# A change to a kernel

A Trainium2 kernel in raw Bass. Each change is traced through the code before it is run; then its result is given, and at the end why.

## The inputs

From the reference program:

~~~python
D_MODEL = 1024
BATCH = 1
SEQ = 256
DEPTH = 2
GRID_W = 64
CTX_LEN = 256
NA_HEADS = 8
NA_HEAD_DIM = 64
NA_WIDTH = NA_HEADS * NA_HEAD_DIM
NA_KR_MAX = 8
NA_KC = 16
SC_WIDTH = D_MODEL - NA_WIDTH
SC_CONV_W = 3
IN_WIDTH = 3 * NA_WIDTH + 3 * SC_WIDTH
CONF_CONV_W = 31
N_EXPERTS = 16
N_GROUPS = 4
EXPERTS_PER_GROUP = N_EXPERTS // N_GROUPS
TOP_K = 2
EXPERT_FF = 512
N_EVEN = (DEPTH + 1) // 2
N_ODD = DEPTH // 2
EPS = 1e-6
kernel_name = "hybrid_natten_shortconv_conformer_grouped_moe_dit"
SPLITS = [NA_WIDTH, 2 * NA_WIDTH, 3 * NA_WIDTH, 3 * NA_WIDTH + SC_WIDTH, 3 * NA_WIDTH + 2 * SC_WIDTH]
_drawn_inputs = setup_inputs
def setup_inputs(seed: int = 0) -> dict:
    key = jax.random.key(seed)
    ks = iter(jax.random.split(key, 32))
    nrm = lambda shape, s: jax.random.normal(next(ks), shape, jnp.float32) * s
    d = D_MODEL
    return {
        "x": nrm((BATCH, SEQ, d), 1.0),
        "c": nrm((BATCH, d), 1.0),
        "ctx": nrm((BATCH, CTX_LEN, d), 1.0),
        "c_ctx": nrm((d,), 1.0),
        "norm1_g": 1.0 + nrm((DEPTH, d), 0.02),
        "norm2_g": 1.0 + nrm((DEPTH, d), 0.02),
        "w_mod": nrm((DEPTH, d, 6 * d), 0.5 * d ** -0.5),
        "b_mod": nrm((DEPTH, 6 * d), 0.02),
        "na_w_in": nrm((N_EVEN, d, IN_WIDTH), d ** -0.5),
        "na_rpb": nrm((N_EVEN, NA_HEADS, 2 * NA_KR_MAX - 1, 2 * NA_KC - 1), 0.02),
        "sc_conv_w": nrm((N_EVEN, SC_CONV_W, SC_WIDTH), SC_CONV_W ** -0.5),
        "ab_w_out": nrm((N_EVEN, d, d), d ** -0.5),
        "cf_pw1_w": nrm((N_ODD, d, 2 * d), d ** -0.5),
        "cf_pw1_b": nrm((N_ODD, 2 * d), 0.02),
        "cf_dw_w": nrm((N_ODD, CONF_CONV_W, d), CONF_CONV_W ** -0.5),
        "cf_dw_b": nrm((N_ODD, d), 0.02),
        "cf_ln_g": 1.0 + nrm((N_ODD, d), 0.02),
        "cf_ln_b": nrm((N_ODD, d), 0.02),
        "cf_pw2_w": nrm((N_ODD, d, d), d ** -0.5),
        "cf_pw2_b": nrm((N_ODD, d), 0.02),
        "router_w": nrm((d, N_EXPERTS), d ** -0.5),
        "router_b": nrm((N_EXPERTS,), 0.01),
        "moe_w1": nrm((DEPTH, N_EXPERTS, d, EXPERT_FF), d ** -0.5),
        "moe_w3": nrm((DEPTH, N_EXPERTS, d, EXPERT_FF), d ** -0.5),
        "moe_w2": nrm((DEPTH, N_EXPERTS, EXPERT_FF, d), EXPERT_FF ** -0.5),
        "final_g": 1.0 + nrm((d,), 0.02),
    }
def setup_inputs(seed=0):
    import zlib
    import numpy as np
    out = dict(_drawn_inputs(seed))
    spreads = {}
    factors = {'na_rpb': 64.0,
     'cf_pw1_b': 5.407,
     'cf_ln_g': 16.992,
     'cf_ln_b': 7.218,
     'cf_pw2_b': 13.894,
     'final_g': 8.093}
    for name, (base, spread) in spreads.items():
        noise = np.random.default_rng([zlib.crc32(name.encode()), seed]).standard_normal(out[name].shape)
        drawn = base * np.exp(spread * noise) if base else spread * noise
        out[name] = __import__('jax').numpy.asarray(drawn.astype(out[name].dtype))
    for name, factor in factors.items():
        out[name] = (out[name] * factor).astype(out[name].dtype)
    return out
~~~

## The kernel

This version passes the check below. Parts that the changes do not touch are left out, as marked.

~~~python
from contextlib import ExitStack
import concourse.bass as bass
from concourse import mybir
F32 = mybir.dt.float32
F32R = mybir.dt.float32r
I32 = mybir.dt.int32
ALU = mybir.AluOpType
ACT = mybir.ActivationFunctionType
AX = mybir.AxisListType
P = 128
D = 1024
KC = D // P
# ... lines 13 to 18 left out
HEADS = 8
DH = 64
# ... lines 21 to 27 left out
PER_GROUP = EXPERTS // GROUPS
FF = 512
FC = FF // P
# ... lines 31 to 34 left out
UNIT = 1024
RAW = 8
SPL = 6
BLOCK = 256
DENSE = 2
# ... lines 40 to 45 stand in the diff
C_SLOT = C_ROW + TILES * P
C_MASK = C_SLOT + TILES
# ... lines 48 to 50 left out
C_STACK = C_OFF + PER_GROUP ** 2
C_TOK = C_STACK + QUAD
C_N = C_TOK + NT
R_C, R_CC, R_G, R_B, R_CONV, R_PW1, R_DWB, R_LNG, R_LNB = 0, 8, 16, 24, 40, 52, 68, 76, 84
R_N = 92
R_EARLY = R_CONV
# ... lines 57 to 60 left out
BA, BB, BC, BY, BT, BX = (0, 2), (1, 3), 3, 4, 6, 7
# ... lines 62 to 68 left out
def first_stream():
    out = []
    def mod(v):
        out.extend(("mod", v, k) for k in range(KC))
# ... lines 73 to 79 stand in the diff
            w(name, c0, width)
# ... lines 81 to 87 stand in the diff
        out.extend(m)
    mod(0)
# ... lines 90 to 101 stand in the diff
        pw1.extend(("w", "pw1", c, h) for h in range(DENSE))
        pw1.extend(("w", "pw1", D + c, h) for h in range(DENSE))
        pw2.extend(("w", "pw2", c, h) for h in range(DENSE))
    mod = lambda v: [("mod", v, k) for k in range(KC)]
    return mod(8) + pw1 + pw2[:SPL] + mod(9) + mod(10) + pw2[SPL:] + mod(11)
FIRST = first_stream()
SECOND = second_stream()
SECOND_U = len(FIRST) + GROUPS * W_GROUP
MOD_AT = [base + i for base, stream in ((0, FIRST), (SECOND_U, SECOND)) for i, u in enumerate(stream) if by_tensor(u)]
def tensor_count(u):
    return sum(m <= u for m in MOD_AT)
def done_count(u):
    return u + 1 - tensor_count(u)
W_IN = sum(u[0] == "w" and u[1] == "in" for u in FIRST)
W_FIRST = sum(u[0] == "w" for u in FIRST)
# ... lines 117 to 120 left out
SECOND_AT = [SECOND_U + i for i, u in enumerate(SECOND) if not by_tensor(u)]
assert W_GROUP % RAW == 0 and W_GROUP % SPL == 0
PER = {
# ... lines 124 to 147 left out
class Turn:
    def __init__(self, L, g, sems, spill=None, spill_raw=None, after=None):
        self.L, self.g, self.sems, self.spill, self.spill_raw, self.after = L, g, sems, spill, spill_raw, after or {}
    def wait(self, eng, name, k):
        if name in self.after:
            eng.wait_ge(self.sems[name], self.after[name] + k)
            return
        per, base = (f(self.L) for f in PER[name])
        if self.spill is None:
            eng.wait_ge(self.sems[name], self.g * per + (base + k))
        elif k <= 0:
            eng.wait_ge(self.sems[name], GROUPS * per + base + k)
        else:
            eng.wait_ge(self.spill[name], k)
    def sem(self, name):
        return (self.sems if self.spill is None else self.spill)[name]
    def loaded(self, eng, j):
        u = MOE_U[self.L] + j
        if self.spill is None:
            eng.wait_ge(self.sems["raw_in"][u % RAW], self.g * (16 * W_GROUP // RAW) + 16 * (u // RAW + 1))
        else:
            eng.wait_ge(self.spill_raw[u % RAW], 16 * (j // RAW + 1))
    def loaded_sem(self, j):
        u = MOE_U[self.L] + j
        return (self.sems["raw_in"] if self.spill is None else self.spill_raw)[u % RAW]
def program(nc, x, c, ctx, c_ctx, norm1_g, norm2_g, w_mod, b_mod, na_w_in, na_rpb, sc_conv_w, ab_w_out,
            cf_pw1_w, cf_pw1_b, cf_dw_w, cf_dw_b, cf_ln_g, cf_ln_b, cf_pw2_w, cf_pw2_b, router_w, router_b,
            moe_w1, moe_w3, moe_w2, final_g, consts, bias_scratch, mod_scratch, tok_scratch0, tok_scratch1, y_scratch0, y_scratch1, out):
    with ExitStack() as stack:
        def sb(name, shape, dt=F32):
            return stack.enter_context(nc.sbuf_tensor(name, shape, dt))
        def sem(name):
            return stack.enter_context(nc.semaphore(name))
        raw = sb("raw", [P, RAW, UNIT])
# ... lines 182 to 193 left out
        ones = sb("ones", [P, P])
# ... lines 195 to 201 left out
        pair = sb("pair", [P, KC, QUAD])
# ... lines 203 to 205 left out
        def at(name, shape, kb, dt=F32, base=None):
            n = 4
            for s in shape[1:]:
                n *= s
            where = (arena if base is None else base) + int(kb * 1024)
            assert base is not None or int(kb * 1024) + n <= room, (name, kb, room)
            return nc.alloc_sbuf_tensor_at(name, shape, dt, offset=where)
        hThi = at("hThi", [P, 2, KC, SEQ], 0, F32R)
        hTlo = at("hTlo", [P, 2, KC, SEQ], 16, F32R)
        hx = at("hx", [P, NT, D], 32)
# ... lines 216 to 227 stand in the diff
        klo = at("klo", [P, 4, SEQ + CTX], 24, F32R)
        qhi = at("qhi", [P, 4, SEQ], 48, F32R)
# ... lines 230 to 236 left out
        bias = at("bias", [P, HEADS, NT, SEQ], 2 * D * 4 / 1024, base=mods_at)
# ... lines 238 to 243 left out
        xglo = at("xglo", [P, KC, P], 20, F32R)
        silu = at("silu", [P, 2, FF], 24)
# ... lines 246 to 251 stand in the diff
        pick = at("pick", [P, NT, PICKS * P], 8)
        spread_of = at("spread_of", [P, PER_GROUP, SEQ], 46, F32R)
# ... lines 254 to 290 left out
        ps = stack.enter_context(nc.psum_tensor("ps", [P, 8, HALF], F32))
# ... lines 292 to 299 left out
        raw_in = [sem(f"raw_in{i}") for i in range(RAW)]
        w_rounded = sem("w_rounded")
        unit_done = sem("unit_done")
        tensor_unit = sem("tensor_unit")
        w_used = sem("w_used")
# ... lines 305 to 310 stand in the diff
        ones_set = sem("ones_set")
        rows_T = sem("rows_T")
# ... lines 313 to 321 left out
        early_rest = sem("early_rest")
# ... lines 323 to 329 left out
        proj = sem("proj")
        proj_taken = sem("proj_taken")
# ... lines 332 to 337 left out
        rpb_out = sem("rpb_out")
        bias_in = [sem(f"bias_in{h}") for h in range(HEADS)]
# ... lines 340 to 371 left out
        hidT_rounded = sem("hidT_rounded")
# ... lines 373 to 395 left out
        spill_raw = [sem(f"spill_raw_in{i}") for i in range(RAW)]
        sems = {"w_rounded": w_rounded, "w_used": w_used, "unit_done": unit_done, "xg_rounded": xg_rounded,
                "xg_rest": xg_rest, "silu_set": silu_set, "hid_set": hid_set, "hid_T": hid_T,
                "hidT_rounded": hidT_rounded, "hidT_rest": hidT_rest, "y_scaled": y_scaled, "y_rounded": y_rounded,
                "y_rest": y_rest, "scattered": scattered, "x_added": x_added, "raw_in": raw_in,
# ... lines 401 to 404 left out
        def wide_turn(i):
            return Turn(1, GROUPS - 1 + i, sems, after={n: v + i * ONE_WIDE[n] for n, v in AFTER_LOOP.items()})
# ... lines 407 to 412 left out
        def dense(tile, n, h=None):
# ... lines 414 to 419 stand in the diff
            which, value = TILE_END[n]
# ... lines 421 to 423 left out
        def _(eng):
            def free(u):
                if u >= RAW:
                    last = u - RAW
                    if last in MOD_AT:
                        eng.wait_ge(tensor_unit, tensor_count(last))
                    else:
                        eng.wait_ge(unit_done, done_count(last))
            def load_dense(stream, u0):
                for i, unit in enumerate(stream):
                    u = u0 + i
                    free(u)
                    if unit[0] == "mod":
                        _, v, k = unit
                        layer, v = divmod(v, 6)
                        eng.dma_start(raw[:, u % RAW, :], w_mod[layer, k * P:(k + 1) * P, v * D:(v + 1) * D]) \
                           .then_inc(raw_in[u % RAW], 16)
                    else:
                        _, name, c0, h = unit
                        eng.dma_start(dense(raw, u), w_dram[name][:, 4 * h:4 * h + 4, c0:c0 + BLOCK]) \
                           .then_inc(raw_in[u % RAW], 16)
            order = expert_order()
            def load_turn(tn, first):
                for j in range(W_GROUP):
                    slot = (MOE_U[tn.L] + j) % RAW
                    tn.wait(eng, "unit_done", j - RAW + 1)
                    if j < RAW and MOE_U[tn.L] + j - RAW in MOD_AT:
                        eng.wait_ge(tensor_unit, tensor_count(MOE_U[tn.L] + j - RAW))
# ... lines 452 to 465 left out
            def load_spill():
# ... lines 467 to 469 left out
                with eng.If(over > 0):
                    tn = spill_turn()
                    load_turn(tn, group * PER_GROUP)
                    tn.wait(eng, "unit_done", W_GROUP)
# ... lines 474 to 476 left out
            def load_ordered():
# ... lines 478 to 483 left out
                with eng.If(over > 0):
                    tn = wide_turn(1)
                    load_turn(tn, first)
                    tn.wait(eng, "unit_done", W_GROUP)
# ... lines 488 to 496 left out
            def replicate(ch):
# ... lines 498 to 500 left out
                for s in range(SHIFTS // 2):
                    for g in range(SHIFTS):
                        eng.dma_start(urep[s * QUAD:(s + 1) * QUAD, ch % 3, g, :],
                                      uT[g * QUAD:(g + 1) * QUAD, ch, s:s + REP]).then_inc(rep_in[ch % 3], 16)
# ... lines 505 to 516 left out
        def _(eng):
# ... lines 518 to 653 left out
        def _(eng):
            A = nc.scalar
            def round_dense(u, n):
                eng.wait_ge(raw_in[u % RAW], 16 * (u // RAW + 1))
                if n >= SPL:
                    eng.wait_ge(w_used, n - SPL + 1)
                A.copy(whi[:, n % SPL, :], raw[:, u % RAW, :]).then_inc(w_rounded, 1)
            def round_turn(tn, j):
                tn.loaded(eng, j)
                tn.wait(eng, "w_used", j - SPL + 1)
                A.copy(whi[:, (MOE_W[tn.L] + j) % SPL, :], raw[:, (MOE_U[tn.L] + j) % RAW, :]).then_inc(tn.sem("w_rounded"), 1)
# ... lines 665 to 688 left out
            A.copy(cols[:, 16:R_EARLY], ps[:, 4, 16:R_EARLY]).then_inc(cols_set, 1)
            first_row = lambda r: r - R_EARLY
            for r, n, src in ((R_CONV, 12, sc_conv_w[0].rearrange("t (k p) -> (t k) p", p=P)),
# ... lines 692 to 695 left out
                eng.dma_start(stage[first_row(r):first_row(r) + n, :], src).then_inc(rows_in, 16)
            table(ACT.Sqrt)
            eng.wait_ge(tensor_unit, KC)
            A.copy(early_rows[:, 0, :], ps[:, 0, 0:QW]).then_inc(rows_copied, 1)
            eng.wait_ge(rows_T, 2)
            A.copy(cols[:, R_EARLY:R_N], ps[:, 5, 0:R_N - R_EARLY]).then_inc(cols_set, 1)
# ... lines 702 to 717 left out
            A.copy(early_rows[:, 1, :], ps[:, 1, 0:QW]).then_inc(rows_copied, 1)
# ... lines 719 to 733 left out
            for n in range(4):
                tile_done(eng, n)
                A.copy(kT[:, n, :], ps[:, n % 4, :]).then_inc(proj_taken, 1)
                if n % 2 == 1:
                    round_upto(6 + n + 1)
            for n in range(8):
                blk, tile = n // 4, n % 4
                tile_done(eng, 4 + n)
                A.copy(vv[:, tile, blk * BLOCK:(blk + 1) * BLOCK], ps[:, n % 4, 0:BLOCK]).then_inc(proj_taken, 1)
                if n % 4 == 3:
                    round_upto(10 + 2 * (blk + 1))
            eng.wait_ge(proj_taken, 4)
# ... lines 746 to 751 stand in the diff
                    round_upto(14 + n + 1)
            for n in range(4):
                tile_done(eng, 16 + n)
                A.copy(gcT[:, n, :], ps[:, n % 4, 0:SEQ]).then_inc(proj_taken, 1)
# ... lines 756 to 766 left out
            for n in range(4):
                eng.wait_ge(b_set, n + 1)
                A.copy(catHi[:, 4 + n, :], gated[:, n, :]).then_inc(b_rounded, 1)
            for n in range(1, 16 + 2):
                if 2 <= n < 16:
                    exp_of(n)
                if 1 <= n <= 16:
# ... lines 774 to 779 left out
                    A.copy(probT[:, m % 4], ps[:, m % 2, :].rearrange("p (k n) -> p k n", k=4)).then_inc(probT_set, 1)
                if n >= 2 and (n - 2) % 4 == 3:
                    hp = (n - 2) // 4
                    eng.wait_ge(attended, 2 * (hp + 1))
                    A.copy(catHi[:, hp, :], ps[:, 2 + hp % 2, 0:SEQ]).then_inc(a_rounded, 1)
            round_upto(len(dense_units))
            def gate_copy(tn):
                tn.wait(eng, "spread_T", 1)
                A.copy(gate_of[:], ps[:, BX, GATES:GATES + PER_GROUP]).then_inc(tn.sem("spread_set"), 1)
            def spread_copy(tn, a):
                tn.wait(eng, "spread_T", 2 + a)
                A.copy(spread_of[:, 2 * a:2 * a + 2, :].rearrange("p e n -> p (e n)"), ps[:, BX, :]).then_inc(tn.sem("spread_set"), 1)
            def experts(L):
# ... lines 793 to 795 left out
                for t in range(NT):
                    for a in range(2):
                        n = 8 + 8 * L + 2 * t + a
                        eng.wait_ge(h_T, n + 1)
                        A.copy(hTr[:, 4 * a:4 * a + 4, t * P:(t + 1) * P],
# ... lines 801 to 803 left out
                def silu_of(tn, e):
                    tn.wait(eng, "w_used", W13[e] + 4)
# ... lines 806 to 812 stand in the diff
                def y_round_halves(tn):
                    for a in range(2):
                        cut = slice(a * HALF, (a + 1) * HALF)
                        tn.wait(eng, "y_scaled", a + 1)
                        A.copy(yhi[:, cut], yg[:, cut]).then_inc(tn.sem("y_rounded"), 1)
                def xg_copy(done):
                    for a in range(2):
                        A.copy(xghi[:, 4 * a:4 * a + 4, :], ps[:, a, :].rearrange("p (k n) -> p k n", k=4)).then_inc(done, 1)
# ... lines 821 to 823 left out
                def turn(tn, first=HEAD, ahead=HEAD):
                    for j in range(first, W_GROUP):
# ... lines 826 to 835 stand in the diff
                        xg_round(tn.g, 1)
                def wide_xg_round(tn, i, e):
                    tn.wait(eng, "gathered", e + i)
                    for a in range(2):
                        A.copy((xghi, xg2hi)[e % 2][:, 4 * a:4 * a + 4, :],
                               ps[:, WIDE_XG[e] + a, :].rearrange("p (k n) -> p k n", k=4)).then_inc(tn.sem("xg_rounded"), 1)
                def wide_y_round(tn, e):
                    if e < PER_GROUP - 1:
                        tn.wait(eng, "y_scaled", e + 1)
                        A.copy(y_hi[e][:], yg[:]).then_inc(tn.sem("y_rounded"), 1)
                        return
                    for a in range(2):
                        cut = slice(a * HALF, (a + 1) * HALF)
                        tn.wait(eng, "y_scaled", e + 1 + a)
                        A.copy(y_hi[e][:, cut], yg[:, cut]).then_inc(tn.sem("y_rounded"), 1)
                def wide(i):
# ... lines 852 to 855 left out
                    for j in range(W_GROUP):
# ... lines 857 to 860 left out
                            y_round(Turn(L, GROUPS - 1, sems))
# ... lines 862 to 875 stand in the diff
                early = HEAD - L
# ... lines 877 to 882 left out
                A.copy(posB[:], ps[:, BT, 0:SEQ]).then_inc(route_act, 1)
# ... lines 884 to 925 left out
            A.copy(wq[:].rearrange("p k t -> p (k t)"), ps[:, 5, 0:D // QUAD * STEPS]).then_inc(cols_set, 1)
# ... lines 927 to 950 left out
            for q in range(4):
# ... lines 952 to 956 left out
                A.copy(sThi[:, 2 * q:2 * q + 2, :], sT[:, 2 * q:2 * q + 2, :]).then_inc(s_rounded, 1)
# ... lines 958 to 963 left out
        def _(eng):
# ... lines 965 to 970 left out
            def rest_dense(u, n):
                eng.wait_ge(w_rounded, n + 1)
# ... lines 973 to 987 stand in the diff
                row = mrow[:, v % 2, :]
                sums = V.tensor_tensor(row, ps[:, bank, 0:QW], bmr[:, (v - 2) % 4 if v < 6 else v - 6, :], ALU.add)
                if v in GAINS:
                    link(sums)
                    sums = V.scalar_tensor_tensor(out=row, in0=row, scalar=1.0, in1=gnr[:, GAINS.index(v), :], op0=ALU.add, op1=ALU.mult)
                sums.then_inc(mod_row, 1)
# ... lines 994 to 1019 left out
            for b in range(2):
                half = ps[:, 2, 2 * b * P:2 * (b + 1) * P].rearrange("p (h q r) -> p q h r", h=2, q=4)[:, :, :, 0:2]
# ... lines 1022 to 1029 left out
            def early_remainder(k):
                eng.wait_ge(early_h, k + 1)
                V.tensor_tensor(hTlo[:, 0, k, :], xT[0][:, k, :], hThi[:, 0, k, :], ALU.subtract).then_inc(early_rest, 1)
                eng.wait_ge(early_ctx, k + 1)
                V.tensor_tensor(hTlo[:, 1, k, :], xT[1][:, k, :], hThi[:, 1, k, :], ALU.subtract).then_inc(early_rest, 1)
# ... lines 1035 to 1045 left out
            for hp in range(4):
                eng.wait_ge(k_rounded, hp + 1)
                V.tensor_tensor(klo[:, hp, :], kT[:, hp, :], khi[:, hp, :], ALU.subtract).then_inc(k_rest, 1)
            for n in range(4):
                eng.wait_ge(proj_taken, 12 + n + 1)
                V.scalar_tensor_tensor(out=qlo[:, n, :], in0=ps[:, n % 4, 0:SEQ], scalar=float(DH) ** -0.5, in1=qhi[:, n, :],
                                       op0=ALU.mult, op1=ALU.subtract).then_inc(q_rest, 1)
# ... lines 1053 to 1137 left out
            def experts(L):
# ... lines 1139 to 1230 left out
                def rest_turn(tn, j):
                    n = MOE_W[L] + j
                    tn.wait(eng, "w_rounded", j + 1)
                    V.tensor_tensor(wlo[:, n % SPL, :], raw[:, (MOE_U[L] + j) % RAW, :], whi[:, n % SPL, :],
                                    ALU.subtract).then_inc(tn.sem("unit_done"), 1)
                def spill_remainder(tn):
                    for a in range(2):
                        tn.wait(eng, "xg_rounded", a + 1)
                        V.tensor_tensor(xglo[:, 4 * a:4 * a + 4, :], ps[:, a, :].rearrange("p (k n) -> p k n", k=4),
                                        xghi[:, 4 * a:4 * a + 4, :], ALU.subtract).then_inc(tn.sem("xg_rest"), 1)
                def y_free(g):
                    eng.wait_ge(y_put, g * 16 + (80 * L + 16))
                def y_halves(tn):
# ... lines 1244 to 1246 left out
                    for a in range(2):
                        V.tensor_tensor(yg[:, cuts[a]], ps[:, BY + a, :], g2[:, cuts[a]], ALU.mult).then_inc(tn.sem("y_scaled"), 1)
                    for a in range(2):
                        tn.wait(eng, "y_rounded", a + 1)
                        V.tensor_tensor(ylo[:, cuts[a]], yg[:, cuts[a]], yhi[:, cuts[a]], ALU.subtract).then_inc(tn.sem("y_rest"), 1)
                def xg_remainder(g, ahead=0):
                    for a in range(2):
                        eng.wait_ge(xg_rounded, g * 2 + (8 * L + 1 + a + 2 * ahead))
                        V.tensor_tensor(xglo[:, 4 * a:4 * a + 4, :], ps[:, a, :].rearrange("p (k n) -> p k n", k=4),
                                        xghi[:, 4 * a:4 * a + 4, :], ALU.subtract).then_inc(xg_rest, 1)
# ... lines 1257 to 1262 left out
                def y_remainder(tn):
                    tn.wait(eng, "y_rounded", 1)
                    V.tensor_tensor(ylo[:], yg[:], yhi[:], ALU.subtract).then_inc(tn.sem("y_rest"), 1)
                def x_add(tn, i, bank=BX):
                    t, half = i // 2, i % 2
# ... lines 1268 to 1272 left out
                def hid_mul(tn, e):
                    tn.wait(eng, "silu_set", e + 1)
                    tn.wait(eng, "w_used", W13[e] + 8)
                    if tn.after:
# ... lines 1277 to 1282 left out
                        gate = gspill[:, e:e + 1]
                    V.scalar_tensor_tensor(out=hid[:], in0=silu[:, e % 2, :], scalar=gate, in1=ps[:, BB[e % 2], :],
# ... lines 1285 to 1291 stand in the diff
                    both = rt[:, GSEL:GATE + 1].rearrange("p a t (g e) -> p (a t) g e", g=GROUPS)
                    each = pairs[:, 0, 0:4, :].rearrange("p q (g e) -> p q g e", g=GROUPS)
# ... lines 1294 to 1309 left out
                def turn(tn, first=HEAD, ahead=HEAD, prepare=False):
                    looped = tn.spill is None
                    for j in range(first, W_GROUP):
# ... lines 1313 to 1317 left out
                            if j == 5:
                                y_scale(tn)
# ... lines 1320 to 1326 stand in the diff
                            link(set_spread(cst[:, at_:at_ + 1]))
                            eng.wait_ge(y_back, 16 * (L + 1))
# ... lines 1329 to 1335 stand in the diff
                        xg_remainder(tn.g, 1)
                g2 = (g2keep[:], mods[:, 5 * D:6 * D])[L]
                mod_filled(eng, 6 * L + 5)
                def wide_xg_rest(tn, i, e):
                    for a in range(2):
                        tn.wait(eng, "xg_rounded", 2 * (e - 1 + i) + a + 1)
                        V.tensor_tensor((xglo, xg2lo)[e % 2][:, 4 * a:4 * a + 4, :],
                                        ps[:, WIDE_XG[e] + a, :].rearrange("p (k n) -> p k n", k=4),
                                        (xghi, xg2hi)[e % 2][:, 4 * a:4 * a + 4, :], ALU.subtract).then_inc(tn.sem("xg_rest"), 1)
                def wide_y_scale(tn, e):
                    tn.wait(eng, "w_used", WIDE_Y[e])
                    tn.wait(eng, "y_rest", e)
                    if e < PER_GROUP - 1:
                        V.tensor_tensor(yg[:].rearrange("p (a n) -> p a n", a=2), ps[:, WIDE_BY[e]:WIDE_BY[e] + 2, :],
                                        g2.rearrange("p (a n) -> p a n", a=2), ALU.mult).then_inc(tn.sem("y_scaled"), 1)
                        return
                    for a in range(2):
                        cut = slice(a * HALF, (a + 1) * HALF)
                        V.tensor_tensor(yg[:, cut], ps[:, WIDE_BY[e] + a, :], g2[:, cut], ALU.mult).then_inc(tn.sem("y_scaled"), 1)
                def wide_y_rest(tn, e):
                    if e < PER_GROUP - 1:
                        tn.wait(eng, "y_rounded", e + 1)
                        V.tensor_tensor(y_lo[e][:], yg[:], y_hi[e][:], ALU.subtract).then_inc(tn.sem("y_rest"), 1)
                        return
                    for a in range(2):
                        cut = slice(a * HALF, (a + 1) * HALF)
                        tn.wait(eng, "y_rounded", e + 1 + a)
                        V.tensor_tensor(y_lo[e][:, cut], yg[:, cut], y_hi[e][:, cut], ALU.subtract).then_inc(tn.sem("y_rest"), 1)
                def wide(i):
# ... lines 1365 to 1376 left out
                    for j in range(W_GROUP):
# ... lines 1378 to 1384 left out
                        for e in range(PER_GROUP):
                            if j == W13[e] + 8 + 5:
# ... lines 1387 to 1393 stand in the diff
                            if j == WIDE_Y[e] + 5:
# ... lines 1395 to 1397 left out
                        if i == 0:
                            for k in range(4):
# ... lines 1400 to 1406 stand in the diff
                    for k in range(4):
# ... lines 1408 to 1478 left out
            for t in range(NT):
                rest_second(t + 1)
                for a in range(2):
                    n = 12 + 2 * t + a
                    eng.wait_ge(hT_rounded, n - 8 + 1)
                    hi = fThi[:, 4 * a:4 * a + 4, t * P:(t + 1) * P]
                    lo = fTlo[:, 4 * a:4 * a + 4, t * P:(t + 1) * P]
                    V.tensor_tensor(lo, ps[:, 2 * t + a, :].rearrange("p (k n) -> p k n", k=4), hi, ALU.subtract).then_inc(hT_rest, 1)
# ... lines 1487 to 1524 left out
            for q in range(4):
                eng.wait_ge(s_rounded, q + 1)
                V.tensor_tensor(sTlo[:, 2 * q:2 * q + 2, :], sT[:, 2 * q:2 * q + 2, :], sThi[:, 2 * q:2 * q + 2, :],
                                ALU.subtract).then_inc(s_rest, 1)
# ... lines 1529 to 1550 left out
        def _(eng):
            T = nc.tensor
            def three(dst, lhi, llo, rhi, rlo, first, last):
                T.matmul(dst, lhi, rhi, start=first, stop=False)
                T.matmul(dst, llo, rhi, start=False, stop=False)
                return T.matmul(dst, lhi, rlo, start=False, stop=last)
            mod_units = [(base + i, unit[1], unit[2]) for base, stream in ((0, FIRST), (SECOND_U, SECOND))
                         for i, unit in enumerate(stream) if by_tensor(unit)]
            def mod_unit(bank):
                u, v, k = mod_units.pop(0)
                eng.wait_ge(raw_in[u % RAW], 16 * (u // RAW + 1))
# ... lines 1562 to 1565 left out
            def mods_before(u, most=None):
                while mod_units and mod_units[0][0] < u and most != 0:
                    v, k = mod_units[0][1:]
                    if k == 0 and v >= 4:
                        eng.wait_ge(mod_row, v - 3)
# ... lines 1571 to 1575 left out
            T.transpose(ps[:, 4, 0:R_EARLY], early[:], cst[0:R_EARLY, C_ID:C_ID + R_EARLY]).then_inc(rows_T, 1)
# ... lines 1577 to 1584 left out
            T.transpose(ps[:, 5, 0:R_N - R_EARLY], stage[:], cst[0:R_N - R_EARLY, C_ID:C_ID + R_N - R_EARLY]).then_inc(rows_T, 1)
# ... lines 1586 to 1609 left out
            w_unit = [u for u, unit in enumerate(FIRST) if unit[0] == "w"] + SECOND_AT
            def have(n):
                u = w_unit[n]
                mods_before(u)
                eng.wait_ge(unit_done, done_count(u))
            def wpart(n0, k, part, c0, width):
                tile = (whi, wlo)[part]
                return dense(tile, n0 + k // 4)[:, k % 4, c0:c0 + width]
            def finish(ins, last):
                ins.then_inc(w_used if last else proj, 1)
                nproj[0] += 1
            def xc(k, part):
# ... lines 1622 to 1630 stand in the diff
                    if width_tok > HALF // 2:
                        dst = dst.rearrange("p (a n) -> p a n", a=2)
                    for k in range(KC):
                        T.matmul(dst, wpart(n0, k, 0, m * P, P), acts(k, 0), start=(k == 0), stop=False)
                        i2 = T.matmul(dst, wpart(n0, k, 1, m * P, P), acts(k, 0), start=False, stop=False)
                        i3 = T.matmul(dst, wpart(n0, k, 0, m * P, P), acts(k, 1), start=False, stop=(k == KC - 1))
                        if m == 1 and k == 3:
                            i3.then_inc(w_used, 1)
                        if k % 4 == 1 and n0 + 4 < W_IN:
                            mods_before(w_unit[n0 + 4], 1)
                    finish(i3, m == 1)
                nw[0] += DENSE
# ... lines 1643 to 1648 stand in the diff
                    for k in range(KC):
                        T.matmul(dst, acts(k, 0, t), wpart(n0, k, 0, 0, BLOCK), start=(k == 0), stop=False)
                        T.matmul(dst, acts(k, 0, t), wpart(n0, k, 1, 0, BLOCK), start=False, stop=False)
                        i3 = T.matmul(dst, acts(k, 1, t), wpart(n0, k, 0, 0, BLOCK), start=False, stop=(k == KC - 1))
                        if i == len(tiles) - 1 and k == 3:
                            i3.then_inc(w_used, 1)
                        if n0 < W_IN and k == 1 and len(tiles) == 4:
                            mods_before(w_unit[n0 + 4], 1)
# ... lines 1657 to 1664 left out
            n0 = nw[0]
            for k in range(KC):
                if k % 4 == 0:
                    have(n0 + k // 4)
                eng.wait_ge(early_rest, 2 * (k + 1))
# ... lines 1670 to 1693 left out
            def score(n):
                hp, lo, t = n // 4, n % 2 * DH, n // 2 % 2
# ... lines 1696 to 1701 left out
            def attend(n):
# ... lines 1703 to 1706 left out
                for q in range(4):
                    for m in (n, n + 1):
                        h, lo = 2 * hp + m % 2, m % 2 * DH
# ... lines 1710 to 1779 left out
            def experts(L):
# ... lines 1781 to 1853 left out
                def scatter(tn, i, bank=None, halves=False):
                    t, half = i // 2, i % 2
# ... lines 1856 to 1871 left out
                def turn(tn, prepare=False, ahead=True):
                    looped = tn.spill is None
                    for j in range(W_GROUP):
# ... lines 1875 to 1883 left out
                        for ee in range(PER_GROUP):
                            if j == HID_T[ee]:
# ... lines 1886 to 1892 left out
                        tn.wait(eng, "unit_done", j + 1)
                        if name == "w2":
                            if q == 0:
# ... lines 1896 to 1902 stand in the diff
                            bank = (BA if name == "w1" else BB)[e % 2]
                            for k in range(2):
                                cut = slice(k * FF, (k + 1) * FF)
                                ins = three(ps[:, bank, :], xghi[:, 2 * q + k, :], xglo[:, 2 * q + k, :],
# ... lines 1907 to 1920 left out
                def wide_scatter(tn, e):
                    tn.wait(eng, "y_rest", e + 1)
                    for i in range(4):
                        t, half = i // 2, i % 2
# ... lines 1925 to 1933 left out
                def wide(i):
# ... lines 1935 to 1942 left out
                    for j in range(W_GROUP):
# ... lines 1944 to 1960 left out
                        for ee in range(PER_GROUP):
                            if j == HID_T[ee]:
# ... lines 1963 to 1969 left out
                        tn.wait(eng, "unit_done", j + 1)
                        if name == "w2":
                            if q == 0:
                                tn.wait(eng, "hidT_rest", e + 1)
                                if e:
# ... lines 1975 to 1981 stand in the diff
                                tn.wait(eng, "xg_rest", 2 * (e + i))
                            bank = (BA if name == "w1" else BB)[e % 2]
                            for k in range(2):
                                cut = slice(k * FF, (k + 1) * FF)
                                ins = three(ps[:, bank, :], (xghi, xg2hi)[e % 2][:, 2 * q + k, :], (xglo, xg2lo)[e % 2][:, 2 * q + k, :],
# ... lines 1987 to 2048 left out
            for j in range(4):
                if j == 2:
                    eng.wait_ge(mod_row, 7)
                    eng.wait_ge(cols_set, 4)
                for part_i in range(2):
                    for m in range(2):
                        dst = ps[:, 2 * j + m, part_i * SEQ:(part_i + 1) * SEQ]
                        for k in range(KC):
                            if m == 0 and k % 4 == 0:
                                if j == 0 and part_i == 0:
                                    eng.wait_ge(hT_rest, 3 + k // 4)
                                eng.wait_ge(unit_done, done_count(SECOND_AT[done_n - SECOND_W + k // 4]))
# ... lines 2061 to 2082 left out
            for b in range(4):
                eng.wait_ge(unit_done, done_count(SECOND_AT[done_n - SECOND_W + 1]))
                for t in range(NT):
# ... lines 2086 to 2088 left out
                    for k in range(KC):
                        if npj == 0 and k % 2 == 0:
                            if k:
                                mods_before(SECOND_U + SECOND.index(("mod", 11, 0)), 1)
# ... lines 2093 to 2099 left out
                        if npj == 1 and k == 3:
                            mods_before(SECOND_U + SECOND.index(("mod", 11, 0)), 1)
                    ins.then_inc(w_used if t == NT - 1 else proj, 1)
                    npj += 1
# ... lines 2104 to 2110 stand in the diff
WIDE_SPREAD = [28, 36]
GATES = 16
# ... lines 2113 to 2118 left out
WIDE_BY = [BY, BY, BY, 0]
LAST_BANKS = [2, 3, BX, BT]
GAINS = (4, 7, 10)
SUM_AFTER = {13: 2, 21: 3}
def mod_bank(v):
    return 6 + v % 2 if v < 7 else BY + v % 2
# ... lines 2125 to 2128 left out
    for per, blocks in ((2, 2), (4, 2), (2, 2), (2, 2), (2, 2), (2, 2), (2, 4), (2, 8), (2, 4)):
        for _ in range(blocks):
# ... lines 2131 to 2135 left out
                out.append(("proj", tiles))
# ... lines 2137 to 2142 left out
def shape_constants():
# ... lines 2144 to 2156 left out
    k[:, C_STACK:C_STACK + QUAD] = np.tile(np.eye(QUAD), (P // QUAD, 1))
# ... lines 2158 to 2182 left out
~~~

## The check

Each version is built for the chip and then run in the instruction-level simulator with its race detector on. The run must end, and the outputs must be finite and agree with the reference within bounds. A version can fail by a data race, a semaphore race, a deadlock, NaN or inf, wrong values, a read of memory that it has not written, or a refusal by the build. The simulator fills memory that was never written with NaN and refuses most reads of bytes that still belong to an earlier tile.

## Change 1, to the kernel above

~~~diff
--- before.py
+++ after.py
@@ -40,6 +40,7 @@
 W_EXPERT = 12
 W_GROUP = PER_GROUP * W_EXPERT
 MODS = 12
+SUMMED = range(2, 5)
 QUAD = 32
 QW = D // 4
 C_ID, C_TRI, C_ROW = 0, P, 2 * P
@@ -73,7 +74,7 @@
     def w(name, c0, width):
         for c in range(c0, c0 + width, BLOCK):
             out.extend(("w", name, c, h) for h in range(DENSE))
-    def among(name_cols, mods_, per):
+    def among(name_cols, mods_, before):
         m = [("mod", v, k) for v in mods_ for k in range(KC)]
         first = len(out)
         for name, c0, width in name_cols:
@@ -81,7 +82,7 @@
         units = out[first:]
         del out[first:]
         for i, u in enumerate(units):
-            here = int((i + 1) * per) - int(i * per)
+            here = before(i + 1) - before(i)
             out.extend(m[:here])
             del m[:here]
             out.append(u)
@@ -90,12 +91,12 @@
     mod(1)
     w("in", NA, NA)
     among([("in", 2 * NA, NA), ("in", 0, NA), ("in", 3 * NA + SC, SC), ("in", 3 * NA + 2 * SC, SC), ("in", 3 * NA, SC)],
-          range(2, 5), 1)
-    among([("out", 0, D)], (5, 6), 2)
+          SUMMED, lambda i: 3 * i if i <= 4 else 12 + 6 * (i - 4) // 7)
+    among([("out", 0, D)], (5, 6), lambda i: 2 * i)
     mod(7)
     return out
 def by_tensor(unit):
-    return unit[0] == "mod"
+    return unit[0] == "mod" and unit[1] not in SUMMED
 def second_stream():
     pw1, pw2 = [], []
     for c in range(0, D, BLOCK):
@@ -216,12 +217,13 @@
         hc = at("hc", [P, NT, D], 40)
         ctxt = at("ctxt", [P, NT, D], 52)
         early = at("early", [R_EARLY, P], 0)
-        stage = at("stage", [R_N - R_EARLY, P], 69)
+        stage = at("stage", [R_N - R_EARLY, P], 68.625)
         early_rows = at("early_rows", [P, 2, QW], 20)
         smod = at("smod", [P, 2 * KC, 2], 68.5)
         xT = (at("xT", [P, KC, SEQ], 60), at("ctxT", [P, KC, SEQ], 0, base=mods_at))
         dwsort = at("dwsort", [STEPS, SHIFTS * D], 8, base=mods_at)
-        rpbt = at("rpbt", [HEADS * 7, P], 68)
+        rpbt = at("rpbt", [HEADS * 7, P], 48)
+        mod_acc = (at("mod_acc0", [P, D], 64.25), at("mod_acc1", [P, D], 69.15625))
         kT = at("kT", [P, 4, SEQ + CTX], 32)
         vv = at("vv", [P, 4, NA], 40)
         khi = at("khi", [P, 4, SEQ + CTX], 8, F32R)
@@ -246,6 +248,8 @@
         hid = at("hid", [P, FF], 28)
         hidThi = at("hidThi", [P, FC, P], 30, F32R)
         hidTlo = at("hidTlo", [P, FC, P], 32, F32R)
+        last_hidT = (at("lastThi", [P, FC, P], 46, F32R), at("lastTlo", [P, FC, P], 48, F32R))
+        wide_hidT = (at("wideThi", [P, FC, P], 68, F32R), at("wideTlo", [P, FC, P], 70, F32R))
         yg = at("yg", [P, D], 34)
         yhi = at("yhi", [P, D], 38, F32R)
         ylo = at("ylo", [P, D], 42, F32R)
@@ -305,6 +309,7 @@
         mod_bias_in = sem("mod_bias_in")
         rows_clear = sem("rows_clear")
         mod_row = sem("mod_row")
+        mod_summed = sem("mod_summed")
         mod_out = [sem("mod_out0"), sem("mod_out1")]
         mod_in = [sem(f"mod_in{i}") for i in range(4)]
         final_in = sem("final_in")
@@ -414,6 +419,8 @@
             return tile[:, n % (RAW if tile is raw else SPL), :].rearrange("p (k n) -> p k n", k=KC // DENSE)
         def mod_filled(eng, v):
             eng.wait_ge(mod_in[v % 4], 16 * ((v + 2) // 4))
+        def hidden_T(tn, e):
+            return (hidThi, hidTlo) if e < PER_GROUP - 1 else wide_hidT if tn.after else last_hidT
         def moe_slot(tile, n):
             return tile[:, n % (RAW if tile is raw else SPL), :]
         def tile_done(eng, n):
@@ -746,6 +753,8 @@
             for hp in range(4):
                 A.copy(khi[:, hp, :], kT[:, hp, :]).then_inc(k_rounded, 1)
             for n in range(4):
+                if n == 0:
+                    eng.wait_ge(rpb_out, 16)
                 tile_done(eng, 12 + n)
                 A.mul(qhi[:, n, :], ps[:, n % 4, 0:SEQ], float(DH) ** -0.5).then_inc(proj_taken, 1)
                 if n % 2 == 1:
@@ -806,7 +815,7 @@
                     A.activation(silu[:, e % 2, :], ps[:, BA[e % 2], :], ACT.Silu).then_inc(tn.sem("silu_set"), 1)
                 def hidT_round(tn, e):
                     tn.wait(eng, "hid_T", e + 1)
-                    A.copy(hidThi[:], ps[:, BT, :].rearrange("p (k n) -> p k n", k=4)).then_inc(tn.sem("hidT_rounded"), 1)
+                    A.copy(hidden_T(tn, e)[0][:], ps[:, BT, :].rearrange("p (k n) -> p k n", k=4)).then_inc(tn.sem("hidT_rounded"), 1)
                 def y_round(tn):
                     tn.wait(eng, "y_scaled", 1)
                     A.copy(yhi[:], yg[:]).then_inc(tn.sem("y_rounded"), 1)
@@ -826,10 +835,9 @@
                         for e in range(PER_GROUP):
                             if j == W13[e] + 4 + 5:
                                 silu_of(tn, e)
-                            if j == HID_T[e] + 6:
+                            if j == HID_ROUND[e]:
                                 hidT_round(tn, e)
                         round_turn(tn, j)
-                    hidT_round(tn, PER_GROUP - 1)
                     for j in range(W_GROUP, W_GROUP + ahead):
                         round_turn(tn, j)
                     if ahead:
@@ -862,14 +870,13 @@
                         for e in range(PER_GROUP):
                             if j == W13[e] + 4 + 5:
                                 silu_of(tn, e)
-                            if j == HID_T[e] + 6:
+                            if j == HID_ROUND[e]:
                                 hidT_round(tn, e)
                             if e and j == WIDE_GATHER[e] + 4 + e // 2 * 2:
                                 wide_xg_round(tn, i, e)
                             if j == WIDE_Y[e] + 8:
                                 wide_y_round(tn, e)
                         round_turn(tn, j)
-                    hidT_round(tn, PER_GROUP - 1)
                     for e in range(2, PER_GROUP):
                         wide_y_round(tn, e)
                 start = Turn(L, 0, sems)
@@ -973,15 +980,35 @@
                 V.tensor_tensor(wlo[:, n % SPL, :], raw[:, u % RAW, :], whi[:, n % SPL, :], ALU.subtract).then_inc(unit_done, 1)
             todo = [u for u, unit in enumerate(FIRST) if not by_tensor(unit)]
             nw = [0]
+            def mod_add(u):
+                _, v, k = FIRST[u]
+                eng.wait_ge(raw_in[u % RAW], 16 * (u // RAW + 1))
+                acc = mod_acc[v % 2]
+                if u == FIRST.index(("mod", SUMMED[0], 0)):
+                    eng.wait_ge(early_rest, 2 * KC)
+                if k == 0 and v > SUMMED[1]:
+                    eng.wait_ge(mod_summed, v - SUMMED[1])
+                if k == 0:
+                    V.tensor_scalar(acc[:], raw[:, u % RAW, :], pair[:, k, 0:1], None, ALU.mult).then_inc(unit_done, 1)
+                else:
+                    eng.wait_ge(unit_done, done_count(FIRST.index(("mod", v, k - 1))))
+                    V.scalar_tensor_tensor(out=acc[:], in0=raw[:, u % RAW, :], scalar=pair[:, k, 0:1], in1=acc[:],
+                                           op0=ALU.mult, op1=ALU.add).then_inc(unit_done, 1)
             def upto(k):
                 while nw[0] < k:
+                    if FIRST[todo[0]][0] == "mod":
+                        mod_add(todo.pop(0))
+                        continue
                     rest_dense(todo.pop(0), nw[0])
                     nw[0] += 1
                     if nw[0] - 1 in SUM_AFTER:
                         mod_sum(SUM_AFTER[nw[0] - 1])
             def mod_sum(v):
                 bank = mod_bank(v)
-                eng.wait_ge(tensor_unit, KC * (v + 1))
+                if v in SUMMED:
+                    eng.wait_ge(mod_summed, v - SUMMED[0] + 1)
+                else:
+                    eng.wait_ge(tensor_unit, KC * (v + 1 - len(SUMMED)))
                 eng.wait_ge(mod_bias_in, 16 * (4 if v < 6 else 5))
                 if v >= 4:
                     eng.wait_ge(mod_out[v % 2], 16 * (v // 2 - 1))
@@ -1285,7 +1312,8 @@
                                            op0=ALU.mult, op1=ALU.mult).then_inc(tn.sem("hid_set"), 1)
                 def hidT_remainder(tn, e):
                     tn.wait(eng, "hidT_rounded", e + 1)
-                    V.tensor_tensor(hidTlo[:], ps[:, BT, :].rearrange("p (k n) -> p k n", k=4), hidThi[:], ALU.subtract) \
+                    hi, lo = hidden_T(tn, e)
+                    V.tensor_tensor(lo[:], ps[:, BT, :].rearrange("p (k n) -> p k n", k=4), hi[:], ALU.subtract) \
                      .then_inc(tn.sem("hidT_rest"), 1)
                 def wide_select():
                     RR0, RR1 = rt[:, RR, 0, :], rt[:, RR, 1, :]
@@ -1320,7 +1348,7 @@
                         for e in range(PER_GROUP):
                             if j == W13[e] + 8 + 5:
                                 hid_mul(tn, e)
-                            if j == HID_T[e] + 6:
+                            if j == HID_ROUND[e]:
                                 hidT_remainder(tn, e)
                         if looped and not ahead and j == BACK:
                             at_ = tn.g + C_SLOT
@@ -1329,7 +1357,6 @@
                             for t in range(NT):
                                 link(V.tensor_tensor(xres[:, t, :], xres[:, t, :], yback[:, t, :], ALU.add))
                         rest_turn(tn, j)
-                    hidT_remainder(tn, PER_GROUP - 1)
                     for j in range(W_GROUP, W_GROUP + ahead):
                         rest_turn(tn, j)
                     if ahead:
@@ -1387,7 +1414,7 @@
                                 if e == 0:
                                     tn.wait(eng, "spread_set", 1)
                                 hid_mul(tn, e)
-                            if j == HID_T[e] + 6:
+                            if j == HID_ROUND[e]:
                                 hidT_remainder(tn, e)
                             if e and j == WIDE_GATHER[e] + 4 + e // 2 * 2:
                                 wide_xg_rest(tn, i, e)
@@ -1400,7 +1427,6 @@
                                 if j == SCATTER[k] + 6:
                                     x_add(last, k)
                         rest_turn(tn, j)
-                    hidT_remainder(tn, PER_GROUP - 1)
                     for e in range(2, PER_GROUP):
                         wide_y_scale(tn, e)
                         wide_y_rest(tn, e)
@@ -1622,9 +1648,21 @@
                 return (hThi, hTlo)[part][:, :, k, :]
             def xonly(k, part):
                 return (hThi, hTlo)[part][:, 0, k, :]
+            to_sum = list(SUMMED)
+            def sum_mods(n):
+                while to_sum and FIRST.index(("mod", to_sum[0], KC - 1)) < w_unit[n]:
+                    v = to_sum.pop(0)
+                    eng.wait_ge(unit_done, done_count(FIRST.index(("mod", v, KC - 1))))
+                    if v >= 4:
+                        eng.wait_ge(mod_row, v - 3)
+                    for q in range(4):
+                        ins = T.matmul(ps[q * QUAD:(q + 1) * QUAD, mod_bank(v), 0:QW], ones[:, 0:QUAD],
+                                       mod_acc[v % 2][:, q * QW:(q + 1) * QW], start=True, stop=True)
+                    ins.then_inc(mod_summed, 1)
             def block_left(acts, width_tok, banks, free):
                 n0 = nw[0]
                 have(n0 + 1)
+                sum_mods(n0 + 1)
                 for m in range(2):
                     free(nproj[0])
                     dst = ps[:, banks[nproj[0] % len(banks)], 0:width_tok]
@@ -1643,6 +1681,7 @@
             def block_right(acts, tiles, banks, free):
                 n0 = nw[0]
                 have(n0 + 1)
+                sum_mods(n0 + 1)
                 for i, t in enumerate(tiles):
                     free(nproj[0])
                     dst = ps[:, banks[nproj[0] % len(banks)], 0:BLOCK]
@@ -1896,7 +1935,7 @@
                                 tn.wait(eng, "hidT_rest", e + 1)
                             for half in range(2):
                                 cut = slice(half * HALF, (half + 1) * HALF)
-                                ins = three(ps[:, BY + half, :], hidThi[:, q, :], hidTlo[:, q, :],
+                                ins = three(ps[:, BY + half, :], hidden_T(tn, e)[0][:, q, :], hidden_T(tn, e)[1][:, q, :],
                                             moe_slot(whi, n)[:, cut], moe_slot(wlo, n)[:, cut],
                                             e == 0 and q == 0, e == PER_GROUP - 1 and q == 3)
                         else:
@@ -1975,7 +2014,7 @@
                                     tn.wait(eng, "y_scaled", min(e, 2))
                             for half in range(2):
                                 cut = slice(half * HALF, (half + 1) * HALF)
-                                ins = three(ps[:, WIDE_BY[e] + half, :], hidThi[:, q, :], hidTlo[:, q, :],
+                                ins = three(ps[:, WIDE_BY[e] + half, :], hidden_T(tn, e)[0][:, q, :], hidden_T(tn, e)[1][:, q, :],
                                             moe_slot(whi, n)[:, cut], moe_slot(wlo, n)[:, cut], q == 0, q == 3)
                         else:
                             if name == "w1" and q == 0 and (e or i):
@@ -2104,7 +2143,8 @@
                 done_n += DENSE
             experts(1)
 W13 = [expert_order().index((e, "w1")) * 4 for e in range(PER_GROUP)]
-HID_T = [12, 20, 32, 44]
+HID_T = [12, 20, 32, 42]
+HID_ROUND = [18, 26, 38, 47]
 SCATTER = [10, 13, 16, 19]
 XG_AT = 2
 WIDE_PREFIX = 28
~~~

### Trace

1. The diff in order.
- `SUMMED = range(2, 5)`: mods 2 to 4 leave the TensorE path.
- `among`: `per` becomes a function `before`, so FIRST is reordered.
- `by_tensor`: changes MOD_AT, `tensor_count`, `done_count` and `todo`.
- Placement: `stage` 69 to 68.625, `rpbt` 68 to 48; new `mod_acc`, `last_hidT`, `wide_hidT`.
- New semaphore `mod_summed`; new helper `hidden_T`.
- ScalarE: wait on `rpb_out` before `qhi`; `hidT_round` at HID_ROUND, with the tail call removed.
- VectorE: `mod_add`, `upto`, `mod_sum`; `hidT_remainder` moved the same way.
- TensorE: `sum_mods` in both block functions; w2 reads `hidden_T`.
- HID_T[3] goes from 44 to 42; HID_ROUND is `[18, 26, 38, 47]`.

2. Stream order. mod 0 is u 0-7, mod 1 is 8-15, w0-w3 are 16-19. `before` gives three mods ahead of each of the next four units: mods 20-22, w4=23, mods 24-26, w5=27, 28-30, w6=31, 32-34, w7=35. Then w8=36 with none, (3,4)=37, w9=38, and so on: (3,7)=43, w12=44, (4,0)=45, w13=46, (4,1)=47, w14=48, w15=49, (4,2)=50. (4,7) precedes w21. `before(18)` is 12+84//7=24, so all 24 mods are placed, and len(FIRST) is unchanged.

3. Counts. For w7, `done_count(35)` is 36-16=20: w0-w3, twelve mods, w4-w7. VectorE increments `unit_done` in exactly this order because `todo` is FIRST filtered by `not by_tensor`. For `mod_sum(5)`, `KC * (v + 1 - len(SUMMED))` is 24, which is mods 0, 1 and 5. For v=11 it is 72, nine mods. Both agree. The PER base for `unit_done` is left out; if it used W_FIRST it would now be 24 low. `done_count` exists for this quantity, but the line itself is unseen.

4. `mod_add` operands: SBUF fp32 tensors and a [P,1] pointer scalar, all starting at partition 0, legal for VectorE. The read-after-write on `acc` is covered by `eng.wait_ge(unit_done, done_count(FIRST.index(("mod", v, k - 1))))`. The Trainium skill's VectorE page says that AWS's compiler treats a same-engine read-after-write as needing a semaphore, and a wait on one is present. For v=4, k=0, reuse of `mod_acc[0]` waits `mod_summed` 1, which TensorE raises on the last matmul that reads mod 2. Matmuls complete in order, so all four reads are over.

5. Does `raw` survive until `mod_add` reads it? Slot u%8 is reloaded only after `unit_done` reaches `done_count(u)`, and `raw_in` is waited at 16*(u//8+1). This closes for u=20 (slot 4, value 48) and u=45 (slot 5, value 96).

6. `sum_mods`. Block n0=6 has `w_unit[7]`=35 > 29, so mod 2 is summed there; mod 3 at n0=12 (43 < 46); mod 4 at n0=20. Banks are 6, 7, 6. Mod 4 waits `mod_row` 1, the evacuation of mod 2. The four matmuls write 32-partition quadrants with `start=True`; the Trainium skill's PSUM page limits clearing to the quadrants written, so they do not disturb one another. Column 0 of `pair` must carry c: early code takes two rows per quadrant (`[:, :, :, 0:2]`), consistent with c in column 0 and c_ctx in column 1. Every row of the quadrant now holds the x sum.

7. Is `ones` written before TensorE reads it? `ones_set` exists, but the writer is left out and no wait on it is printed. By block n0=6 TensorE has waited on many VectorE counts, which order a writer on VectorE; another writer stays undecided.

8. Could VectorE and TensorE wait on each other? `mod_sum(2)` follows rest w13 and needs TensorE's block 6, which needs only w7 done. `mod_add(4,0)` follows w12 and needs the same event. `mod_sum(3)` follows w21 and needs block 12. Block 20's `mod_row` 1 comes after w13. No cycle. The first `mod_add` waits `early_rest` 16, which VectorE itself raises in `early_remainder`. An `upto` beyond 4 placed before that loop would hang; those calls (1035-1045) are left out. ScalarE rounding w5 (u=27) needs only w3's remainder, so it does not force the mods earlier.

9. Early memory in KiB. `mod_acc0` is 64.25-68.25, over xT[0] (60-68). `early_rest` 16 means every VectorE read of xT[0] is done, and each followed the ScalarE rounding through `early_rounded`. `smod` is 68.5-68.625, `stage` 68.625-69.125, `mod_acc1` 69.15625-73.15625: disjoint. `rpbt` 48-48.5 lies between hc (40-48) and ctxt (52-60), and shares only with `qhi` (48-52), whose first write waits `rpb_out` 16. `room` and the other attention placements are left out.

10. Hidden transposes. Values of HID_T fit W13=[0,8,20,32]: the old ones equal W13+12. For e=3, w1/w3 are units 32-39, e=2's w2 is 40-43, e=3's w2 is 44-47. TensorE stops ahead of unit 42 for `hid_set` 4. VectorE does `hid_mul` at j=45, so it first needs rest 44, hence ScalarE round 44, hence `w_used` 39. TensorE has used 42. `silu_of` is at j=41 with `w_used` 36. No hang.

11. ScalarE at j=47 waits `hid_T` 4 before round 47, having done rounds 45 and 46 (`w_used` 40, 41). VectorE's remainder at j=47 follows rest 46. TensorE units 42 and 43 need `unit_done` 43 and 44, and unit 44 needs 45 plus `hidT_rest` 4. All are reached, and round 47 then needs `w_used` 42, already met.

12. Is the BT bank free at j=42? e=2's w2 began at unit 40 after `hidT_rest` 3, and that remainder read BT after the ScalarE copy. Both reads are over before the transpose at 42.

13. Units 42 and 43 still read `hidThi`/`hidTlo` for e=2 while e=3 is rounded. `hidden_T` sends e=3 elsewhere: writer, remainder and both w2 readers use the same helper. The next turn's e=0 write follows a TensorE transpose issued after those reads.

14. `last_hidT` at 46-50 covers exactly `spread_of` (46-50, 4096 bytes). Can the two meet? `spread_copy` waits `spread_T` 2 or more, raised by TensorE work tied to WIDE_SPREAD positions 28 and 36, after the last looped turn's w2 matmuls. Wide turns use `wide_hidT` at 68-72 because `tn.after` is set. The overlap closes by order; tenants of 68-72 in layer 1 are left out.

15. The wide loop also has `wide_y_round` and `wide_y_scale` for e>=2 after the loop, still behind the j=47 calls. The order of `hidT_rounded` counts is unchanged.

16. Weighing: no printed line yields a fault. The riskiest new access is VectorE writing `mod_acc0` over xT[0], closed by `eng.wait_ge(early_rest, 2 * KC)`; next is `last_hidT` over `spread_of`, closed by TensorE order and `spread_T`. Residual risk lies in the unseen PER base, the `upto` call sites and the placements. The forecast is a pass.

Verdict before the run: it passes the check (chance of passing: 73 in 100).

### Result

The version passed the check.

## Why change 1 passed

A near version failed with a data race:

~~~text
RaceCondition: Single-core race (core 0)
WRITE(qhi_68) without proper synchronization with prior op READ(rpbt_61) that updates rpb_out to 16, but this WRITE only waited on rpb_out >= 0. The prior op is SDMA packets on SWDGE queue 0 (qPoolDynamic) engines 0,1,2,3,4,5,6,7,8,9,10,11,12,13 (#12 on engine 0).
Prior Instruction I-1907 :  PL DMACopy wait:S[tensor_unit]>=16 out=[dt.float32@bias_scratch_set:[[128, 3584], [1, 1], [1, 128]]] in=[dt.float32@rpbt_61_set:[[128, 56], [0, 64], [1, 128]]] queue=qPoolDynamic mode=Copy oob_is_err=True cce_op=AluOpType.bypass single_packet=False ant_dge_precooked=False  update:S[rpb_out]+=16
[cut]
~~~

From that version to this one:

~~~diff
--- before.py
+++ after.py
@@ -75,5 +75,5 @@
         for c in range(c0, c0 + width, BLOCK):
             out.extend(("w", name, c, h) for h in range(DENSE))
-    def among(name_cols, mods_, per):
+    def among(name_cols, mods_, before):
         m = [("mod", v, k) for v in mods_ for k in range(KC)]
         first = len(out)
@@ -83,5 +83,5 @@
         del out[first:]
         for i, u in enumerate(units):
-            here = int((i + 1) * per) - int(i * per)
+            here = before(i + 1) - before(i)
             out.extend(m[:here])
             del m[:here]
@@ -92,6 +92,6 @@
     w("in", NA, NA)
     among([("in", 2 * NA, NA), ("in", 0, NA), ("in", 3 * NA + SC, SC), ("in", 3 * NA + 2 * SC, SC), ("in", 3 * NA, SC)],
-          SUMMED, 1.2)
-    among([("out", 0, D)], (5, 6), 2)
+          SUMMED, lambda i: 3 * i if i <= 4 else 12 + 6 * (i - 4) // 7)
+    among([("out", 0, D)], (5, 6), lambda i: 2 * i)
     mod(7)
     return out
@@ -754,4 +754,6 @@
                 A.copy(khi[:, hp, :], kT[:, hp, :]).then_inc(k_rounded, 1)
             for n in range(4):
+                if n == 0:
+                    eng.wait_ge(rpb_out, 16)
                 tile_done(eng, 12 + n)
                 A.mul(qhi[:, n, :], ps[:, n % 4, 0:SEQ], float(DH) ** -0.5).then_inc(proj_taken, 1)
@@ -1680,4 +1682,5 @@
                 n0 = nw[0]
                 have(n0 + 1)
+                sum_mods(n0 + 1)
                 for i, t in enumerate(tiles):
                     free(nproj[0])
~~~

The easiest place to break was moving `rpbt` from 68 to 48. Its 512 bytes per partition (48 to 48.5 KiB) now lie under `qhi[:, 0, :]` (48 to 49 KiB). The table is the source of a DMA to `bias_scratch` on the Pool queue, while `qhi` is written by ScalarE after the projection matmuls. The printed waits ahead of that write, the call of `tile_done` and the `eng.wait_ge(proj_taken, 4)` before the `khi` loop, do not name `rpb_out`. The added `eng.wait_ge(rpb_out, 16)` at `n == 0` orders the write after the DMA's full count, and the later `qhi` writes follow it on the same queue.

The near version lacked this line. It also differed in the order of the `mod` units and in the `sum_mods` call of `block_right`, and neither of these waits on `rpb_out`. Its message pairs `WRITE(qhi_68)` with `READ(rpbt_61)` and says the write "only waited on rpb_out >= 0", while I-1907 raises `rpb_out` by 16. Before the change, the separate address 68 kept `rpbt` away from `qhi`.

The deciding rule is in the message: a compute write over a DMA's source must be ordered after that DMA's completion. The Trainium skill's DMA page gives the threshold, since only the full 16 means that all of the transfer is done. No chip run is shown.

The trace in hindsight. Step 9 decided it: it found `qhi` over `rpbt` and the wait on `rpb_out` 16.

Step 8 is false in "needs only w3's remainder": the loads of u=20 to 23, earlier on the same queue as u=27, also wait `tensor_unit` 13 to 16. Step 9 is false in "shares only with `qhi`": `spread_of` (46 to 50) and `lastTlo` (48 to 50) also cover 48 to 48.5, though much later.

Steps 3, 7, 8, 9 and 14 leaned on left-out lines: the PER base, the `ones` writer, the `upto` calls, other placements and the `spread_T` increments. Step 6 inferred the column of `pair`, and step 10 inferred `W13`. The pass settles those doubts for the simulator's run only.

To carry over. When a buffer that a DMA still reads is moved to a new address, find the first writer of every buffer sharing those bytes and check that its write is ordered after that DMA's reads, for example by a wait of its engine on that DMA's full completion count.
